# A change to a kernel

A Trainium2 kernel in raw Bass. Each change is traced through the code before it is run; then its result is given, and at the end why.

## The inputs

From the reference program:

~~~python
D_MODEL = 1024
BATCH = 1
SEQ = 512
DEPTH = 1
DEC_BATCH = 8
DEC_SEQ = 1
PAST_LEN = 256
PAGE_SIZE = 128
HEAD_DIM = 64
H_FOX = 8
H_NSA = 8
H_KV = 2
GQA_GROUP = H_NSA // H_KV
W_FOX = H_FOX * HEAD_DIM
W_NSA = H_NSA * HEAD_DIM
W_KV = H_KV * HEAD_DIM
D_FF = 2816
CMP_STRIDE = 16
CMP_LEN = 32
CMP_RATIO = CMP_LEN // CMP_STRIDE
CMP_HIDDEN = HEAD_DIM
SLC_LEN = 64
SLC_TOPN = 16
WINDOW = 512
ROPE_THETA = 10000.0
Q_BLOCK = 128
EPS = 1e-6
NEG = -1e30
FORCE_SCORE = 1e4
N_PAGES = PAST_LEN // PAGE_SIZE
N_POOL = (5 * DEC_BATCH * N_PAGES + 3) // 4
WIN_BUF = min(WINDOW, PAST_LEN)
IN_SPLITS = (W_FOX, W_FOX, W_FOX, H_FOX, W_NSA, 6 * W_KV, 3 * H_NSA)
IN_COLS = W_FOX * 3 + H_FOX + W_NSA + 6 * W_KV + 3 * H_NSA
kernel_name = 'hymba_fox_nsa_macaron_decode_step'
~~~

The reference program's inputs, by name, type and shape:

~~~text
x_prompt: float32 [1, 512, 1024]
x_sample: float32 [8, 1, 1024]
cache_fox_kv: float32 [1, 20, 128, 2, 8, 64]
cache_fox_logf: float32 [1, 20, 128, 8]
cache_nsa_kv: float32 [1, 20, 128, 4, 2, 64]
state_nsa_win_kv: float32 [1, 8, 256, 2, 2, 64]
page_table: int32 [8, 2]
g_ffn1_pre: float32 [1, 1024]
w_ffn1_gate: float32 [1, 1024, 2816]
w_ffn1_up: float32 [1, 1024, 2816]
w_ffn1_down: float32 [1, 2816, 1024]
g_ffn1_post: float32 [1, 1024]
g_mix_pre: float32 [1, 1024]
w_in: float32 [1, 1024, 2848]
b_fox_f: float32 [1, 8]
w_cmpk_1: float32 [1, 2048, 64]
w_cmpk_2: float32 [1, 64, 64]
pe_cmpk: float32 [1, 32, 64]
w_cmpv_1: float32 [1, 2048, 64]
w_cmpv_2: float32 [1, 64, 64]
pe_cmpv: float32 [1, 32, 64]
g_fox_out: float32 [1, 512]
g_nsa_out: float32 [1, 512]
w_out: float32 [1, 1024, 1024]
g_mix_post: float32 [1, 1024]
g_ffn2_pre: float32 [1, 1024]
w_ffn2_gate: float32 [1, 1024, 2816]
w_ffn2_up: float32 [1, 1024, 2816]
w_ffn2_down: float32 [1, 2816, 1024]
g_ffn2_post: float32 [1, 1024]
~~~

## The kernel

This version passes the check below. Parts that the changes do not touch are left out, as marked.

~~~python
from contextlib import ExitStack
import numpy as np
import concourse.bass as bass
from concourse import mybir
F32 = mybir.dt.float32
F32R = mybir.dt.float32r
BF16 = mybir.dt.bfloat16
I32 = mybir.dt.int32
ALU = mybir.AluOpType
ACT = mybir.ActivationFunctionType
AX = mybir.AxisListType
P = 128
D_MODEL, SEQ, DEC, PAST, PAGE = 1024, 512, 8, 256, 128
TOK = SEQ + DEC
HALF = TOK // 2
DH, HF, HN, HKV = 64, 8, 8, 2
D_FF = 2816
CMP_STRIDE, CMP_LEN = 16, 32
THETA, EPS, NEG = 10000.0, 1e-6, -1e30
KT = D_MODEL // P
# ... lines 21 to 24 left out
NPG = PAST // PAGE
NPAGE = DEC * NPG
N_POOL = (5 * NPAGE + 3) // 4
NEWK = PAST + 1
N_CMP = (SEQ - CMP_LEN) // CMP_STRIDE + 1
N_CMP_S = (PAST - CMP_LEN) // CMP_STRIDE + 1
XLEN = SEQ + DEC * PAST + CMP_LEN
N_WIN = (XLEN - CMP_LEN) // CMP_STRIDE + 1
KCMP = NEWK + N_CMP_S
ROWS = DEC * HF
WARM = (34, 28, 20)
# ... lines 36 to 50 stand in the diff
ROPED = ("nq", "cmpk", "slck", "wink")
AUXED = ROPED + ("fg", "fv", "slcv", "winv")
# ... lines 53 to 55 left out
CONSTS = [("ident", P), ("ones", P), ("rot", P), ("cos", TOK), ("sin", TOK), ("cmask", P), ("cok", P),
          ("pick", 4 * ROWS), ("is_h", HF), ("is_b", DEC), ("is_kv", HKV), ("eps", 2),
          ("causal", P), ("sel", HF * P)]
GAINS = ["ffn1_pre", "ffn1_post", "mix_pre", "out", "mix_post", "ffn2_pre", "ffn2_post"]
FFN_ITEMS = 2 * FT + 2 * 2 * KT
IT_PROJ = FFN_ITEMS
IT_OUT = IT_PROJ + NPROJ
# ... lines 63 to 79 left out
def transfers():
    out, k = [], 0
    for f in (1, 2):
        part = []
# ... lines 84 to 106 left out
        self.kind, self.g, self.size, before, gates = phase
# ... lines 108 to 122 left out
def layer_kernel(nc, I, O):
    with ExitStack() as ctx:
        made = {}
        def sem(name):
            if name not in made:
                made[name] = ctx.enter_context(nc.semaphore(name))
            return made[name]
# ... lines 130 to 135 left out
        def since(name, stage, n):
            each, stages = signals[name]
            return n + each * stages.index(stage)
# ... lines 139 to 141 left out
        class Region:
            def __init__(self, start, size):
                self.at, self.end = start, start + size
            def put(self, name, shape, dt):
                here = self.at
                size = int(np.prod(shape[1:])) * (2 if dt == BF16 else 4)
                self.at += -(-size // 32) * 32
                assert self.at <= self.end, (name, self.at, self.end)
                return nc.alloc_sbuf_tensor_at(name, shape, dt, offset=here)
        cc, ncol = const_columns()
        kept = cc["causal"][0]
        tile_b = TOK * 4
# ... lines 154 to 165 left out
        fk_new = fixed.put("fk_new", [P, 4, DEC], F32)
        nk_new = fixed.put("nk_new", [P, 2, DEC], F32)
        fq_new = fixed.put("fq_new", [P, 4, DEC], F32)
        nq_new = fixed.put("nq_new", [P, 4, DEC], F32)
# ... lines 170 to 174 left out
        XH = dense.put("XH", [P, KT, TOK], F32R)
        xl0 = dense.at
        XL = dense.put("XL", [P, KT, TOK], F32R)
        w_at = dense.at
        RAW = dense.put("RAW", [P, 2, 2, KT * P], F32)
        WH = dense.put("WH", [P, 2, KT * P], F32R)
        WL = dense.put("WL", [P, 2, KT * P], F32R)
# ... lines 182 to 193 left out
        OT = att.put("OT", [P, 8, TOK], F32)
# ... lines 195 to 197 left out
        f0 = att.at
# ... lines 199 to 206 left out
        r0 = att.at
# ... lines 208 to 221 left out
        QBN = att.put("QBN", [P, DEC * 32], F32)
# ... lines 223 to 241 left out
        KF = [at(f"KF{n}", [P, 4, NEWK], kf0 + kf_b * n if n < 5 else xh0 + 32768 + kf_b * (n - 5))
# ... lines 243 to 260 left out
        QBF = at("QBF", [P, 4, DEC * 32], f0)
        PCT = at("PCT", [P, 2, SEQ], f0 + 4096)
        KW = at("KW", [P, DEC, NEWK], f0 + 8192)
        VS = at("VS", [P, NPAGE, P], f0 + 8192 + 4 * DEC * NEWK)
        KD = at("KD", [P, DEC, NEWK], t0)
# ... lines 266 to 272 stand in the diff
            a, b = cc[name]
            return C[:, a:b]
        ident, ones = const("ident"), const("ones")
        cos, sin = const("cos"), const("sin")
        def gain(name, t):
            n = KT * GAINS.index(name) + t
            return gains[:, n:n + 1]
        def halves(slot):
            return ps[:, 2 * slot:2 * slot + 2, 0:HALF]
        def two(ap):
            return ap.rearrange("p (a n) -> p a n", a=2)
# ... lines 284 to 287 left out
        def view(ap, start, dims):
            return bass.AP(ap.tensor, ap.offset + start, [list(ap.ap[0])] + dims)
# ... lines 290 to 305 left out
        used = sem("items_used")
# ... lines 307 to 367 left out
        def _(sp):
# ... lines 369 to 419 left out
            for n in (0, 1):
                for odd in (0, 1):
                    part = slice(64 * odd, 64 * odd + 64)
# ... lines 423 to 449 left out
            sp.wait_ge(sem("cmp_cleared"), HKV)
# ... lines 451 to 466 left out
            sp.wait_ge(sem("cmp_hid"), 2)
# ... lines 468 to 471 left out
            for g in range(NPAGE):
# ... lines 473 to 477 left out
            sp.dma_start(KW[:, :, 0:PAST], I["win_k"]).then_inc(sem("kw_in"), 16)
            for g in range(NPAGE):
# ... lines 480 to 487 stand in the diff
            sp.wait_ge(sem("kf_scored"), 1)
            sp.dma_start(VW[:, :, :], I["win_v"]).then_inc(sem("vw_in"), 16)
# ... lines 490 to 496 left out
        def _(act):
            split, split_behind = splitter(act, "hi")
            def finished(s, t, par, number):
                if number is None or number >= 2:
                    act.wait_ge(sem("acc"), since("acc", s, t - 1))
                nc.scalar.activation(SQ[:, par, :], row(Y, t), ACT.Square).then_inc(sem("ysq"), 1)
                act.wait_ge(sem("ysq"), since("ysq", s, t + 1))
                g = KT * GAINS.index(POST[s])
                col = gains[:, bass.ds(t + g, 1)] if number is None else gains[:, t + g:t + g + 1]
                nc.scalar.activation(row(Y, t), row(Y, t), ACT.Copy, scale=col).then_inc(sem("yg"), 1)
            def rstd(s, kind, factor, dst, done):
                if s == "0":
                    nc.scalar.preload_act_table_set("natural_log_exp_and_others")
                act.wait_ge(sem(kind), since(kind, s, 1))
                e = 1 if factor == 4 else 0
                nc.scalar.activation(two(ST[:, 0, :]), halves(2), ACT.Ln, scale=factor / D_MODEL,
                                     bias=const("eps")[:, e:e + 1]).then_inc(sem(kind + "_ln"), 1)
                act.wait_ge(sem(kind + "_ln"), since(kind + "_ln", s, 1))
                nc.scalar.activation(dst, ST[:, 0, :], ACT.Exp, scale=-0.5).then_inc(sem(done), 1)
            def operands(s, name, arrived):
                for t in range(KT):
                    arrived(t)
                    nc.scalar.activation(XH[:, t, :], H[:, t, :], ACT.Copy, scale=gain(name, t)).then_inc(
                        sem("xhi"), 1)
                    nc.scalar.activation(Y[:, t, :], H[:, t, :], ACT.Square).then_inc(sem("hsq"), 1)
# ... lines 522 to 553 left out
            def arrived(t):
# ... lines 555 to 562 left out
            def stacks(j):
# ... lines 564 to 575 left out
                else:
                    for g in range(HKV):
                        part = slice(64 * g, 64 * g + 64)
# ... lines 579 to 606 left out
            def softplus():
# ... lines 608 to 611 left out
                nc.scalar.activation(LF[3][32:40, :], LF[2][32:40, :], ACT.Ln,
                                     bias=ones[32:40, 0:1]).then_inc(sem("lf_ln"), 1)
# ... lines 614 to 634 left out
            def pair_out(t):
# ... lines 636 to 638 left out
                nc.scalar.copy(OT[:, t, 0:SEQ], ps[:, 6 + t % 2, :]).then_inc(sem("att_out"), 1)
# ... lines 640 to 645 left out
            def exponentials(m):
                act.wait_ge(sem("att_max"), m + 1)
                for v in (2 * m, 2 * m + 1):
# ... lines 649 to 651 left out
                    nc.scalar.activation(weights(v)[:, 0:W], ps[:, score_bank(v), 0:W], ACT.Exp,
                                         bias=row_max[:, v:v + 1], accum_out=row_sum[:, v:v + 1]).then_inc(
                        sem("att_exp"), 1)
# ... lines 655 to 660 stand in the diff
                        act.wait_ge(sem("cmp_hid"), n + 1)
                        for kv in range(HKV):
                            c = kv * N_SEG
                            q = nc.scalar.copy(HID[64 * kv:64 * kv + 64, n, :], ps[0:64, 4 + n, c:c + N_WIN])
                        q.then_inc(sem("hid_first"), 1)
                elif m == AT_CMP_KV:
                    act.wait_ge(sem("cmp_kv"), 1)
                    for kv in range(HKV):
                        for half in range(2):
                            nc.scalar.copy(KC[64 * half:64 * half + 64, kv, :], ps[64 * kv:64 * kv + 64, 4, 0:32])
                    nc.scalar.copy(kc_new[:, :], ps[:, 4, 32:160]).then_inc(sem("kc_out"), 1)
                elif m == AT_CMP_BACK:
                    act.wait_ge(sem("cmp_back"), 1)
                    nc.scalar.copy(PCT[:, 0, :], ps[:, 4, :]).then_inc(sem("cmp_pct0"), 1)
                elif m == AT_NSA_KEYS:
                    act.wait_ge(sem("d_scored"), 1)
                    nc.scalar.copy(SC[1][:, :], ps[0:ROWS, 4, 0:KCMP]).then_inc(sem("sn_out"), 1)
                elif m == AT_TURN:
                    act.wait_ge(sem("d_turned"), 1)
                    act.wait_ge(sem("pz_cleared"), 1)
                    for n in range(3):
                        for g in range(NPG):
# ... lines 683 to 688 stand in the diff
                    nc.scalar.activation(HG[:, :, :], HG[:, :, :], ACT.Exp, scale=GELU[1]).then_inc(
                        sem("gelu_exp"), 1)
                elif m == AT_CMP_SCORES + 2:
                    act.wait_ge(sem("cmp_shift"), 1)
                    nc.scalar.activation(SCM[:, :, :, :], SCM[:, :, :, :], ACT.Exp).then_inc(sem("cmp_exp"), 1)
                elif m == AT_FOX_KEYS + 1:
                    act.wait_ge(sem("d_max"), 1)
                    decode_exp(0, 0, 0, NEWK)
                elif m == AT_NSA_KEYS + 1:
                    act.wait_ge(sem("d_max"), 2)
# ... lines 699 to 704 stand in the diff
                    if m == 2:
                        ropes_free()
# ... lines 707 to 716 left out
                for t in tiles:
                    pair_out(t)
# ... lines 719 to 744 stand in the diff
                finished("b", t, t % 2, t)
            after("b", "ffn2_pre")
            ffn(1, "c")
            after("c", None)
            for t in range(KT):
                act.wait_ge(sem("mixed"), since("mixed", "c", t + 1))
                act.dma_start(O["y"][:, t, :], H[:, t, :]).then_inc(sem("y_stored"), 16)
        @block.vector
        def _(dve):
            split, split_behind = splitter(dve, "lo")
# ... lines 755 to 759 left out
            def low(s, name, t):
                dve.wait_ge(sem("xhi"), since("xhi", s, t + 1))
                src = OT if s == "o" else H
                nc.vector.scalar_tensor_tensor(out=XL[:, t, :], in0=src[:, t, :], scalar=gain(name, t),
                                               in1=XH[:, t, :], op0=ALU.mult, op1=ALU.subtract).then_inc(
                    sem("xlo"), 1)
            def token_rstd(s):
                dve.wait_ge(sem("hsq"), since("hsq", s, KT))
                link(nc.vector.tensor_tensor(Y[:, 4:6, :], Y[:, 4:6, :], Y[:, 6:8, :], ALU.add))
                nc.vector.tensor_tensor(Y[:, 4, :], Y[:, 4, :], Y[:, 5, :], ALU.add).then_inc(
                    sem("hacc"), 1)
                dve.wait_ge(sem("rstd"), since("rstd", s, 1))
            def after(s, name):
                dve.wait_ge(sem("yrstd"), since("yrstd", s, 1))
                for t in range(KT + 2):
                    if t < KT:
                        dve.wait_ge(sem("yg"), since("yg", s, t + 1))
                        if t >= 2:
                            dve.wait_ge(sem("mixed"), since("mixed", s, t - 1))
                        nc.vector.tensor_tensor(UT[:, t % 2, :], Y[:, t, :], GT[:, 0, :], ALU.mult).then_inc(
                            sem("normed"), 1)
                    if 1 <= t <= KT:
                        dve.wait_ge(sem("normed"), since("normed", s, t))
# ... lines 783 to 918 left out
                dve.wait_ge(sem("att_scored"), v + 2)
# ... lines 920 to 930 left out
            def guest(m):
                if m == AT_HIDDEN:
                    for n in (0, 1):
                        dve.wait_ge(sem("hid_first"), n + 1)
                        for kv in range(HKV):
                            c, part = kv * N_SEG + 1, slice(64 * kv, 64 * kv + 64)
# ... lines 937 to 963 left out
                elif m == AT_CMP_BACK:
                    dve.wait_ge(sem("cmp_back"), 2)
# ... lines 966 to 973 left out
                elif m == AT_VALUES:
                    dve.wait_ge(sem("d_pv"), 1)
                    for a in (0, 1):
                        part = slice(ROWS * a, ROWS * a + ROWS)
# ... lines 978 to 980 left out
                    for a in (0, 1):
                        part = slice(ROWS * a, ROWS * a + ROWS)
# ... lines 983 to 985 left out
                elif m == AT_DECODED:
                    dve.wait_ge(sem("d_ot"), 2)
                    for g in (0, 1):
                        for j in (0, 1):
                            q = nc.vector.tensor_copy(
                                OT[64 * j:64 * j + 64, 4 * g:4 * g + 4, SEQ:TOK],
                                view(ps[0:DH, 4, :], g * ROWS + j, [[2, 4], [HF, DEC]]))
                    q.then_inc(sem("o_all"), 1)
            def follow(m):
                if m == AT_HIDDEN:
                    for n in (0, 1):
                        q = nc.vector.tensor_scalar(HID[:, n, 0:N_WIN - 1], HID[:, n, 0:N_WIN - 1],
                                                    HID[:, n, N_WIN - 1:N_WIN], None, ALU.add)
                    link(q)
                    link(nc.vector.tensor_tensor(HG[:, :, :], HID[:, :, 0:N_WIN - 1], HID[:, :, 0:N_WIN - 1],
                                                 ALU.mult))
                elif m == AT_HIDDEN + 1:
                    link(nc.vector.tensor_scalar(HG[:, :, :], HG[:, :, :], GELU[0], 1.0, ALU.mult, op1=ALU.add))
                    link(nc.vector.tensor_tensor(HG[:, :, :], HG[:, :, :], HID[:, :, 0:N_WIN - 1], ALU.mult),
                         "gelu_arg")
                elif m == AT_HIDDEN + 3:
                    dve.wait_ge(sem("gelu_exp"), 1)
                    link(nc.vector.tensor_scalar(HG[:, :, :], HG[:, :, :], 1.0, None, ALU.add))
                    link(nc.vector.reciprocal(HG[:, :, :], HG[:, :, :]))
                    nc.vector.tensor_tensor(HID[:, :, 0:N_WIN - 1], HID[:, :, 0:N_WIN - 1], HG[:, :, :],
                                            ALU.mult).then_inc(sem("cmp_gelu"), 1)
                elif m == AT_CMP_SCORES:
                    nc.vector.reduce_max(cmax[:, :, :], SCM[:, :, :, :], AX.X).then_inc(sem("cmp_max"), 1)
                elif m == AT_PICK:
                    link(nc.vector.reduce_sum(picked[:, :], GB[:, :, :], AX.X))
                    dve.wait_ge(sem("lf_in"), 16 * NPAGE)
                    link(nc.vector.tensor_copy(LFS[:, PAST:NEWK], picked[:, 3:4]))
                    link(nc.vector.tensor_tensor_scan(CUMS[:, :], view(ones[0:ROWS, :], 0, [[0, NEWK]]), LFS[:, :],
# ... lines 1019 to 1035 stand in the diff
                    link(nc.vector.reciprocal(csum[:, :, :], csum[:, :, :]))
                    nc.vector.tensor_tensor(cinv[:, :, :], view(gates[:, :, :], 0, [[24, QT], [3, HN]]),
                                            csum[:, :, :], ALU.mult).then_inc(sem("cmp_inv"), 1)
                elif m == AT_FOX_KEYS:
                    nc.vector.reduce_max(dmax[:, 0:1], SC[0][:, :], AX.X, negate=True).then_inc(sem("d_max"), 1)
                elif m == AT_FOX_KEYS + 2:
                    dve.wait_ge(sem("d_exp"), 1)
                    link(nc.vector.reciprocal(dinv[:, 0:1], dsum[:, 0:1]))
                    link(nc.vector.tensor_scalar(SC[0][:, :], SC[0][:, :], dinv[:, 0:1], None, ALU.mult), "d_p")
                elif m == AT_NSA_KEYS - 1:
                    dve.wait_ge(sem("kd_in"), 16 * NPAGE)
                    nc.vector.tensor_copy(KD[:, :, PAST], nk_new[:, 0, :])
                    dve.wait_ge(sem("kw_in"), 16)
                    nc.vector.tensor_copy(KW[:, :, PAST], nk_new[:, 1, :]).then_inc(sem("kdw_new"), 1)
                elif m == AT_NSA_KEYS:
                    dve.wait_ge(sem("sn_out"), 1)
                    nc.vector.reduce_max(dmax[:, 1:2], SC[1][:, 0:NEWK], AX.X, negate=True)
                    nc.vector.reduce_max(dmax[:, 2:3], SC[2][:, :], AX.X, negate=True)
                    nc.vector.reduce_max(dmax[:, 3:4], SC[1][:, NEWK:KCMP], AX.X, negate=True).then_inc(sem("d_max"), 1)
                elif m == AT_NSA_KEYS + 2:
                    dve.wait_ge(sem("d_exp"), 4)
                    link(nc.vector.reciprocal(dinv[:, 1:4], dsum[:, 1:4]))
                    for n, (buf, a, b) in ((1, (1, 0, NEWK)), (2, (2, 0, NEWK)), (3, (1, NEWK, KCMP))):
                        q = nc.vector.tensor_scalar(SC[buf][:, a:b], SC[buf][:, a:b], dinv[:, n:n + 1],
                                                    picked[:, n % 3:n % 3 + 1], ALU.mult, op1=ALU.mult)
                    link(q, "d_p")
                elif m == AT_NSA_KEYS + 3:
                    for n in range(3):
                        nc.vector.tensor_scalar(PN[:, n, :], const("is_b")[0:ROWS, :], SC[n][:, PAST:NEWK], None,
                                                ALU.mult)
                    link(nc.vector.memset(PCX[:, :, :], 0.0))
                    nc.vector.tensor_tensor(PCX[:, :, 0:N_CMP_S],
                                            view(SC[1][:, NEWK:KCMP], 0, [[0, DEC], [1, N_CMP_S]]),
                                            view(const("is_b")[0:ROWS, :], 0, [[1, DEC], [0, N_CMP_S]]),
                                            ALU.mult).then_inc(sem("d_pn"), 1)
                elif m == AT_VALUES:
# ... lines 1072 to 1077 stand in the diff
                        turn_out(dve, nc.vector.tensor_copy, 2 * (m - 3), "att_even_out")
                    if m < PAIRS:
# ... lines 1080 to 1086 left out
            project()
            dve.wait_ge(sem("lf_stored"), 16)
# ... lines 1089 to 1109 stand in the diff
                dve.wait_ge(used, IT_OUT + t + 1)
                nc.vector.tensor_copy(two(Y[:, t, :]), halves(t % 2)).then_inc(sem("ydone_b"), 1)
                split(IT_OUT + t + 2)
# ... lines 1113 to 1116 left out
        def _(pool):
            nc.gpsimd.memset(fg_new[:, :], 0.0)
            nc.gpsimd.memset(cumb[:, :], 0.0).then_inc(sem("new_cleared"), 1)
            def accumulate(s, t, par, number):
                if number == KT - 1:
                    return
                pool.wait_ge(sem("ysq"), since("ysq", s, t + 1))
# ... lines 1124 to 1126 left out
                pool.wait_ge(sem("acc"), since("acc", s, t))
                nc.gpsimd.tensor_tensor(ACC[:, :], ACC[:, :], SQ[:, par, :], ALU.add).then_inc(
                    sem("acc"), 1)
            def ffn(f, s):
                def body(st):
                    if st.kind == "gu":
                        pool.wait_ge(sem("hid_hi"), since("hid_hi", f, st.gate + 1))
# ... lines 1134 to 1138 left out
            def project():
                for j in range(NPROJ):
                    if TILES[j] in ROPED:
# ... lines 1142 to 1145 left out
                        nc.gpsimd.tensor_tensor(RC[:, :], TR[:, j % 4, :], cos, ALU.mult).then_inc(
                            sem("rope_cos"), 1)
# ... lines 1148 to 1159 stand in the diff
                        sem("cmp_scaled"), 1)
                    pool.wait_ge(sem("cmp_scaled"), 1)
# ... lines 1162 to 1172 stand in the diff
                        if unit(u)[3] < DVE_SCALES:
                            scale_p(pool, nc.gpsimd.tensor_scalar, u)
# ... lines 1175 to 1177 left out
            nc.gpsimd.memset(QBN[:, :], 0.0)
            pool.wait_ge(used, IT_OUT)
            for g in range(HKV):
# ... lines 1181 to 1186 stand in the diff
        @block.tensor
        def _(pe):
            def ready(k):
                pe.wait_ge(w_hi, k + 1)
                pe.wait_ge(w_lo, k + 1)
            def products(par, n, xh, xl, slot, first=True, last=True, kt0=0, arrived=None):
                for kt in range(n):
                    if arrived:
                        arrived(kt)
                    cols = slice(kt * P, kt * P + P)
                    for p, (w, x) in enumerate(((WH, xh), (WH, xl), (WL, xh))):
                        for half in (0, 1):
                            q = nc.tensor.matmul(ps[:, 2 * slot + half, 0:HALF], w[:, par, cols],
                                                 x[:, kt0 + kt, half * HALF:(half + 1) * HALF],
                                                 start=first and kt == 0 and p == 0,
                                                 stop=last and kt == n - 1 and p == 2)
                q.then_inc(used, 1)
            def all_partitions(src, slot, start=True, stop=True):
                for half in (0, 1):
                    q = nc.tensor.matmul(ps[:, 2 * slot + half, 0:HALF], ones,
                                         src[:, half * HALF:(half + 1) * HALF], start=start, stop=stop)
                return q
            def keep_warm(count, bank=7):
                for _ in range(count):
                    nc.tensor.matmul(ps[:, bank, :], cumb[:, 0:P], cumb[:, :], start=True, stop=True)
            def first_operands(s, kt):
                if kt >= KT - HSQ_PE:
# ... lines 1214 to 1216 left out
                    pe.wait_ge(sem("hsq"), since("hsq", s, t + 1))
                    all_partitions(Y[:, t, :], 2, start=t == 0, stop=False)
                pe.wait_ge(sem("xlo"), since("xlo", s, kt + 1))
            def token_squares(s, kt):
                if kt == HSS_AT:
                    pe.wait_ge(sem("hacc"), since("hacc", s, 1))
                    all_partitions(Y[:, HSQ_PE, :], 2, start=False).then_inc(sem("hss"), 1)
            def output_squares(s):
                pe.wait_ge(sem("acc"), since("acc", s, KT - 1))
# ... lines 1226 to 1228 left out
            def ffn(f, before, s):
                def body(st):
                    k = st.M * 2 + IT_F[f]
                    known = st.number
                    if st.kind == "gu":
# ... lines 1234 to 1237 left out
                        products(IT_F[f] % 2, KT, XH, XL, 0,
                                 arrived=(lambda kt: first_operands(before, kt)) if first else None)
# ... lines 1240 to 1242 left out
                        products((IT_F[f] + 1) % 2, KT, XH, XL, 1,
                                 arrived=(lambda kt: token_squares(before, kt)) if first else None)
# ... lines 1245 to 1251 left out
                    for e in (0, 1):
                        arrived = None
                        if known == 0:
                            arrived = lambda kt, e=e: pe.wait_ge(sem("hid_lo"), since("hid_lo", f, hidden + e * n + kt + 1))
                        ready(k + e)
                        products((IT_F[f] + e) % 2, n, UH, UL, st.par, first=e == 0, last=e == 1, kt0=e * n,
                                 arrived=arrived)
# ... lines 1259 to 1312 left out
                                     skip_group_check=True).then_inc(sem("att_scored"), 1)
# ... lines 1314 to 1328 left out
                    pe.wait_ge(sem("att_out"), t - 1)
# ... lines 1330 to 1358 left out
                    q.then_inc(sem("cmp_hid"), 1)
# ... lines 1360 to 1382 left out
                    q.then_inc(sem("cmp_back"), 1)
# ... lines 1384 to 1392 left out
                pe.wait_ge(sem("kf_new"), 1)
# ... lines 1394 to 1430 left out
            def decode_values():
# ... lines 1432 to 1440 left out
                pe.wait_ge(sem("vs_in"), 16 * NPAGE)
# ... lines 1442 to 1460 left out
            def guest(m):
# ... lines 1462 to 1470 left out
                elif m == AT_PICK:
                    pick()
                elif m == AT_FOX_KEYS:
                    fox_keys()
                elif m == AT_NSA_KEYS:
                    nsa_keys_of_decode()
                elif m == AT_TURN:
                    turn_decode()
                elif m == AT_VALUES:
# ... lines 1480 to 1485 stand in the diff
                    pe.wait_ge(sem("hid_v_out"), 1)
                elif m == AT_CMP_KV:
                    pe.wait_ge(sem("kc_out"), 1)
                    pe.wait_ge(sem("vc_out"), 1)
                elif m == AT_CMP_SCORES:
                    pe.wait_ge(sem("cmp_rows_out"), 1)
                elif m == AT_CMP_BACK:
# ... lines 1493 to 1496 left out
                elif m == AT_FOX_KEYS:
                    pe.wait_ge(sem("sf_out"), 1)
                elif m == AT_NSA_KEYS:
                    pe.wait_ge(sem("sn_out"), 1)
                    pe.wait_ge(sem("sw_out"), 1)
                elif m == AT_TURN:
                    pe.wait_ge(sem("d_pz"), 1)
                    pe.wait_ge(sem("d_pnt"), 1)
                elif m == AT_VALUES:
# ... lines 1506 to 1511 stand in the diff
                        pe.wait_ge(sem("stack_hi"), of_kind(NPROJ, STACKED))
# ... lines 1513 to 1530 left out
            pe.wait_ge(sem("projected"), NPROJ)
            pe.wait_ge(sem("turned_out"), of_kind(NPROJ, ("fg", "fv", "slcv", "winv")))
# ... lines 1533 to 1548 stand in the diff
def positions():
    inv = (np.float32(THETA) ** (-np.arange(DH // 2, dtype=np.float32) / np.float32(DH // 2))).astype(np.float32)
    pos = np.concatenate([np.arange(SEQ), np.full(DEC, PAST)]).astype(np.float32)
    ang = np.tile(inv, P // (DH // 2))[:, None] * pos[None, :]
    rot = np.zeros((P, P), np.float32)
    for m in range(P):
        low = m % DH < DH // 2
        rot[m + (DH // 2 if low else -(DH // 2)), m] = -1.0 if low else 1.0
    return np.cos(ang).astype(np.float32), np.sin(ang).astype(np.float32), rot
def constants():
# ... lines 1559 to 1571 left out
        for part in range(3):
            sel[32 * part + h, h, :] = -1.0
    values = {
# ... lines 1575 to 1578 left out
        "eps": np.tile([EPS, 4 * EPS], (P, 1)),
# ... lines 1580 to 1583 left out
def lay_out(x):
# ... lines 1585 to 1592 left out
    cols = [get("g_" + n)[0].reshape(KT, P).T for n in ("ffn1_pre", "ffn1_post", "mix_pre")]
    cols.append(np.concatenate([get("g_fox_out")[0], get("g_nsa_out")[0]]).reshape(KT, P).T)
    cols += [get("g_" + n)[0].reshape(KT, P).T for n in ("mix_post", "ffn2_pre", "ffn2_post")]
    bias = np.zeros((P, 1), np.float32)
    bias[32:32 + HF, 0] = get("b_fox_f")[0]
    out["gains"] = np.concatenate(cols + [bias], axis=1)
    for f in (1, 2):
# ... lines 1600 to 1602 left out
        for g, size in enumerate(GROUPS):
            part = items(down[r:r + size * P])
# ... lines 1605 to 1609 left out
    kv = nq + HN * DH
# ... lines 1611 to 1667 left out
~~~

## The check

Each version is built for the chip and then run in the instruction-level simulator with its race detector on. The run must end, and the outputs must be finite and agree with the reference within bounds. A version can fail by a data race, a semaphore race, a deadlock, NaN or inf, wrong values, a read of memory that it has not written, or a refusal by the build. The simulator fills memory that was never written with NaN and refuses most reads of bytes that still belong to an earlier tile. The race detector takes semaphore waits and drains, with what follows from them, as order. Queue order serves between TensorE's matmuls and transposes, except in the row-tile case below; on another engine it does not order a compute instruction's write after an earlier compute instruction's read, whatever the distance. It also counts as data races, when nothing orders them, two engines on one PSUM bank and 32-partition quadrant, reads included; two matmuls from different row tiles of one tiling mode into one bank and quadrant; and two Pool instructions in which different Q7 cores both read or both write the same 16 partitions, the cores being counted from each operand's start partition. A wait on an engine's compute instruction covers its earlier compute instructions. Most reads of SBUF or PSUM bytes last written under another tensor's name are refused, padding included.

## Change 1, to the kernel above

~~~diff
--- before.py
+++ after.py
@@ -36,15 +36,15 @@
 HSQ_PE, HSS_AT = 4, 2
 DVE_SCALES = 2
 KF_ORDER = (0, 4, 1, 5, 2, 6, 3, 7)
-AT_HIDDEN, AT_CMP_KV, AT_CMP_SCORES, AT_CMP_BACK = 11, 15, 17, 25
-AT_PICK, AT_FOX_KEYS, AT_NSA_KEYS, AT_TURN, AT_VALUES, AT_DECODED = 18, 22, 26, 30, 34, 37
+AT_HIDDEN, AT_CMP_KV, AT_CMP_SCORES, AT_CMP_BACK = 14, 18, 20, 27
+AT_PICK, AT_FOX_KEYS, AT_NSA_KEYS, AT_TURN, AT_VALUES, AT_DECODED, AT_SUMS = 19, 22, 25, 29, 32, 35, 40
 X_PAGES = SEQ // PAGE + NPAGE + 1
 N_SEG = X_PAGES * PAGE // CMP_STRIDE
 SEGS = CMP_STRIDE // 2
 X_DIMS = [[X_PAGES * 2 * PAGE, HKV], [2 * PAGE, X_PAGES], [CMP_STRIDE, PAGE // CMP_STRIDE]]
 GELU = (0.044715, -1.5957691216057308)
 GUESTS = (AT_HIDDEN, AT_CMP_KV, AT_CMP_SCORES, AT_CMP_BACK, AT_PICK, AT_FOX_KEYS, AT_NSA_KEYS, AT_TURN, AT_VALUES,
-          AT_DECODED)
+          AT_DECODED, AT_SUMS)
 TILES = (["fg"] + ["fq"] * 4 + ["fk"] * 4 + ["fv"] * 4
          + ["nq"] * 4 + ["cmpk", "slck", "wink", "cmpv", "slcv", "winv"])
 NPROJ = len(TILES)
@@ -266,7 +266,7 @@
         on = Region(t0, 4 * tile_b)
         OR = on.put("OR", [P, 2, TOK], F32)
         OACC = on.put("OACC", [P, 2, TOK], F32)
-        osq = Region(r0, 4 * tile_b)
+        osq = Region(f0 + 8192, 3 * tile_b)
         OSQ = osq.put("OSQ", [P, 3, TOK], F32)
         ps = ctx.enter_context(nc.psum_tensor("ps", [P, 8, 512], F32))
         def const(name):
@@ -480,8 +480,9 @@
                 sp.dma_start(VS[:, g, :],
                              I["nsa_v"][bass.ds(page[g], 1)].rearrange("a p n -> p (a n)")
                              ).then_inc(sem("vs_in"), 16)
-            sp.wait_ge(sem("cmp_back"), 2)
-            for g in range(NPAGE):
+            for g in (*range(8, NPAGE), *range(8)):
+                if g == 0:
+                    sp.wait_ge(sem("cmp_back"), 2)
                 sp.dma_start(VF[g // 8][:, g % 8, :],
                              I["fox_v"][bass.ds(page[g], 1)].rearrange("a p n -> p (a n)")
                              ).then_inc(sem("vf_in"), 16)
@@ -655,6 +656,20 @@
             def decode_exp(n, buf, a, b):
                 nc.scalar.activation(SC[buf][:, a:b], SC[buf][:, a:b], ACT.Exp, bias=dmax[:, n:n + 1],
                                      accum_out=dsum[:, n:n + 1]).then_inc(sem("d_exp"), 1)
+            def output_square(t):
+                dst = OACC[:, t // 4, :] if t % 4 == 0 else OSQ[:, t % 4 - 1, :]
+                nc.scalar.activation(dst, OT[:, t, :], ACT.Square).then_inc(sem("osq"), 1)
+            def output_log(g):
+                act.wait_ge(sem("oss"), g + 1)
+                nc.scalar.activation(two(OR[:, g, :]), halves(2), ACT.Ln, scale=1.0 / 512,
+                                     bias=const("eps")[:, 0:1]).then_inc(sem("oss_ln"), 1)
+            def output_rstd(g):
+                act.wait_ge(sem("oss_ln"), g + 1)
+                nc.scalar.activation(OR[:, g, :], OR[:, g, :], ACT.Exp, scale=-0.5).then_inc(sem("orstd"), 1)
+            def output_high(t):
+                act.wait_ge(sem("onormed"), t + 1)
+                nc.scalar.activation(XH[:, t, :], OT[:, t, :], ACT.Copy, scale=gain("out", t)).then_inc(
+                    sem("xhi"), 1)
             def guest(m):
                 if m == AT_HIDDEN:
                     for n in (0, 1):
@@ -683,6 +698,8 @@
                             q = nc.scalar.copy(view(PZ[n][:, g, :], 0, [[128, 2], [40, 4], [1, HF]]),
                                                view(ps[:, 4, :], (n * NPG + g) * ROWS, [[32, 2], [HF, 4], [1, HF]]))
                     q.then_inc(sem("d_pz"), 1)
+                elif m == AT_SUMS:
+                    output_log(0)
             def follow(m):
                 if m == AT_HIDDEN + 2:
                     act.wait_ge(sem("gelu_arg"), 1)
@@ -699,6 +716,28 @@
                     decode_exp(1, 1, 0, NEWK)
                     decode_exp(2, 2, 0, NEWK)
                     decode_exp(3, 1, NEWK, KCMP)
+                elif m == AT_DECODED + 1:
+                    act.wait_ge(sem("o_all"), 1)
+                    act.wait_ge(sem("att_out"), 5)
+                    output_square(0)
+                    output_square(1)
+                elif m == AT_DECODED + 2:
+                    output_square(2)
+                    output_square(3)
+                elif m == AT_DECODED + 3:
+                    output_square(4)
+                elif m == AT_SUMS:
+                    output_rstd(0)
+                    act.wait_ge(sem("att_out"), 6)
+                    act.wait_ge(sem("oacc"), 3)
+                    output_square(5)
+                elif m in (AT_SUMS + 1, AT_SUMS + 2):
+                    split(IT_OUT + m - AT_SUMS - 1)
+                elif AT_SUMS + 4 <= m < AT_SUMS + 8:
+                    output_high(m - AT_SUMS - 4)
+                elif m == AT_SUMS + 8:
+                    act.wait_ge(sem("att_out"), 7)
+                    output_square(6)
             def attention():
                 tiles = list(range(8))
                 for m in range(PAIRS + 3):
@@ -719,26 +758,12 @@
             project()
             nc.scalar.preload_act_table_set("natural_log_exp_and_others")
             attention()
-            split(IT_OUT)
-            split(IT_OUT + 1)
-            act.wait_ge(sem("o_all"), 1)
             act.wait_ge(sem("att_out"), 8)
-            for g in (0, 1):
-                for t in range(4):
-                    dst = OACC[:, g, :] if t == 0 else OSQ[:, t - 1, :]
-                    if g == 1 and t > 0:
-                        act.wait_ge(sem("oacc"), t)
-                    nc.scalar.activation(dst, OT[:, 4 * g + t, :], ACT.Square).then_inc(sem("osq"), 1)
-            for g in (0, 1):
-                act.wait_ge(sem("oss"), g + 1)
-                nc.scalar.activation(two(OR[:, g, :]), halves(2 + g), ACT.Ln, scale=1.0 / 512,
-                                     bias=const("eps")[:, 0:1]).then_inc(sem("oss_ln"), 1)
-                act.wait_ge(sem("oss_ln"), g + 1)
-                nc.scalar.activation(OR[:, g, :], OR[:, g, :], ACT.Exp, scale=-0.5).then_inc(sem("orstd"), 1)
-            for t in range(8):
-                act.wait_ge(sem("onormed"), t + 1)
-                nc.scalar.activation(XH[:, t, :], OT[:, t, :], ACT.Copy, scale=gain("out", t)).then_inc(
-                    sem("xhi"), 1)
+            output_square(7)
+            output_log(1)
+            output_rstd(1)
+            for t in range(4, 8):
+                output_high(t)
             for t in range(KT):
                 split(IT_OUT + t + 2)
                 act.wait_ge(sem("ydone_b"), t + 1)
@@ -1019,17 +1044,15 @@
                                                       0.0, ALU.mult, ALU.add))
                 elif m == AT_PICK + 1:
                     dve.wait_ge(sem("qb_cleared"), 1)
-                    for h in range(HF):
-                        part = slice(64 * (h % 2), 64 * (h % 2) + 64)
-                        kv = slice(64 * (h // 4), 64 * (h // 4) + 64)
-                        nc.vector.tensor_copy(view(QBF[part, h // 2, :], h, [[128, 2], [40, 4]]),
-                                              view(fq_new[part, h // 2, :], 0, [[4, 2], [1, 4]]))
-                        q = nc.vector.tensor_copy(view(QBN[kv, :], h, [[128, 2], [40, 4]]),
-                                                  view(nq_new[part, h // 2, :], 0, [[4, 2], [1, 4]]))
+                    for odd in (0, 1):
+                        part = slice(64 * odd, 64 * odd + 64)
+                        nc.vector.tensor_copy(view(QBF[part, :, :], odd, [[DEC * 32 + 2, 4], [128, 2], [40, 4]]),
+                                              view(fq_new[part, :, :], 0, [[DEC, 4], [4, 2], [1, 4]]))
+                        for kv in range(HKV):
+                            q = nc.vector.tensor_copy(
+                                view(QBN[64 * kv:64 * kv + 64, :], 4 * kv + odd, [[2, 2], [128, 2], [40, 4]]),
+                                view(nq_new[part, 2 * kv:2 * kv + 2, :], 0, [[DEC, 2], [4, 2], [1, 4]]))
                     q.then_inc(sem("qb_filled"), 1)
-                    for n in range(DEC):
-                        q = nc.vector.tensor_copy(KF[n][:, :, PAST], fk_new[:, :, KF_ORDER[n]])
-                    q.then_inc(sem("kf_new"), 1)
                 elif m == AT_CMP_SCORES + 3:
                     dve.wait_ge(sem("cmp_exp"), 1)
                     link(nc.vector.reduce_sum(csum[:, :, :], SCM[:, :, :, :], AX.X))
@@ -1072,6 +1095,10 @@
                     nc.vector.reduce_sum(OS[:, 0, :], view(EF[:, :, :, :], 0, [[1, DH], [DH, 2 * HF]]), AX.X)
                     nc.vector.reduce_sum(OS[:, 1, :], view(EN[:, :, :, :], 0, [[1, DH], [DH, 2 * HKV]]),
                                          AX.X).then_inc(sem("d_o"), 1)
+                elif m in (AT_SUMS + 2, AT_SUMS + 3):
+                    split(IT_OUT + m - AT_SUMS - 2)
+                elif AT_SUMS + 5 <= m < AT_SUMS + 9:
+                    low("o", "out", m - AT_SUMS - 5)
             def attention():
                 for m in range(PAIRS + 3):
                     if m >= 3 and m not in GUESTS:
@@ -1089,21 +1116,12 @@
             dve.wait_ge(sem("lf_new"), 1)
             dve.wait_ge(sem("turned_out"), of_kind(NPROJ, ("fg", "fv", "slcv", "winv")))
             attention()
-            split(IT_OUT)
-            split(IT_OUT + 1)
-            for g in (0, 1):
-                for t in range(1, 4):
-                    dve.wait_ge(sem("osq"), 4 * g + t + 1)
-                    if g + t > 1:
-                        dve.wait_ge(sem("oacc"), 3 * g + t - 1)
-                    nc.vector.tensor_tensor(OACC[:, g, :], OACC[:, g, :], OSQ[:, t - 1, :], ALU.add).then_inc(
-                        sem("oacc"), 1)
-            for t in range(9):
+            for t in range(4, 9):
                 if t < 8:
-                    dve.wait_ge(sem("orstd"), t // 4 + 1)
-                    nc.vector.tensor_tensor(OT[:, t, :], OT[:, t, :], OR[:, t // 4, :], ALU.mult).then_inc(
+                    dve.wait_ge(sem("orstd"), 2)
+                    nc.vector.tensor_tensor(OT[:, t, :], OT[:, t, :], OR[:, 1, :], ALU.mult).then_inc(
                         sem("onormed"), 1)
-                if t:
+                if t > 4:
                     dve.wait_ge(sem("onormed"), t)
                     low("o", "out", t - 1)
             for t in range(KT):
@@ -1148,12 +1166,17 @@
             def by_row(t):
                 return view(t[:, :, :], 0, [[HN, QT], [1, HN], [0, 32]])
             def follow(m):
-                if m == AT_CMP_SCORES:
+                if m == AT_PICK - 2:
+                    pool.wait_ge(sem("att_scored"), 4 * HF)
+                    nc.gpsimd.memset(QBF[:, :, :], 0.0).then_inc(sem("qb_cleared"), 1)
+                    pool.wait_ge(sem("cmp_hid"), 2)
+                    for n in range(DEC):
+                        q = nc.gpsimd.tensor_copy(KF[n][:, :, PAST], fk_new[:, :, KF_ORDER[n]])
+                    q.then_inc(sem("kf_new"), 1)
+                elif m == AT_CMP_SCORES:
                     pool.wait_ge(sem("cmp_max"), 1)
                     nc.gpsimd.tensor_tensor(SCM[:, :, :, :], SCM[:, :, :, :], by_row(cmax), ALU.subtract).then_inc(
                         sem("cmp_shift"), 1)
-                    pool.wait_ge(sem("att_scored"), 4 * HF)
-                    nc.gpsimd.memset(QBF[:, :, :], 0.0).then_inc(sem("qb_cleared"), 1)
                 elif m == AT_CMP_SCORES + 4:
                     pool.wait_ge(sem("cmp_inv"), 1)
                     nc.gpsimd.tensor_tensor(SCM[:, :, :, :], SCM[:, :, :, :], by_row(cinv), ALU.mult).then_inc(
@@ -1162,11 +1185,29 @@
                     nc.gpsimd.tensor_tensor(SCM[:, :, :, :], SCM[:, :, :, :],
                                             view(const("cok"), 0, [[32, QT], [0, HN], [1, 32]]), ALU.mult).then_inc(
                         sem("cmp_p"), 1)
-                elif m == AT_CMP_SCORES + 8:
+                elif m == AT_FOX_KEYS + 1:
                     pool.wait_ge(sem("kf_scored"), 1)
                     for n in range(3):
                         q = nc.gpsimd.memset(PZ[n][:, :, :], 0.0)
                     q.then_inc(sem("pz_cleared"), 1)
+                elif m == AT_DECODED + 2:
+                    output_sum(1)
+                    output_sum(2)
+                    output_sum(3)
+                elif m == AT_SUMS:
+                    output_sum(5)
+                elif AT_SUMS + 1 <= m < AT_SUMS + 5:
+                    t = m - AT_SUMS - 1
+                    pool.wait_ge(sem("orstd"), 1)
+                    nc.gpsimd.tensor_tensor(OT[:, t, :], OT[:, t, :], OR[:, 0, :], ALU.mult).then_inc(
+                        sem("onormed"), 1)
+            def output_sum(t):
+                g, n = t // 4, t - t // 4
+                pool.wait_ge(sem("osq"), t + 1)
+                if n > 1:
+                    pool.wait_ge(sem("oacc"), n - 1)
+                nc.gpsimd.tensor_tensor(OACC[:, g, :], OACC[:, g, :], OSQ[:, t % 4 - 1, :], ALU.add).then_inc(
+                    sem("oacc"), 1)
             def attention():
                 for m in range(PAIRS):
                     for u in (2 * m, 2 * m + 1):
@@ -1181,6 +1222,7 @@
                 nc.gpsimd.memset(X[0:64, g, X_PAGES - 1, :, CMP_LEN:PAGE], 0.0).then_inc(sem("cmp_cleared"), 1)
             nc.gpsimd.memset(VCZ[:, :, :], 0.0).then_inc(sem("vc_cleared"), 1)
             attention()
+            output_sum(6)
             for t in range(KT):
                 accumulate("b", t, t % 2, t)
             ffn(1, "c")
@@ -1480,6 +1522,9 @@
                     decode_values()
                 elif m == AT_DECODED:
                     decoded()
+                elif m == AT_SUMS:
+                    pe.wait_ge(sem("oacc"), 3)
+                    all_partitions(OACC[:, 0, :], 2).then_inc(sem("oss"), 1)
             def emptied(m):
                 if m == AT_HIDDEN:
                     pe.wait_ge(sem("hid_k_out"), 1)
@@ -1506,6 +1551,8 @@
                     pe.wait_ge(sem("e_out"), 1)
                 elif m == AT_DECODED:
                     pe.wait_ge(sem("o_all"), 1)
+                elif m == AT_SUMS:
+                    pe.wait_ge(sem("oss_ln"), 1)
             def attention():
                 for m in range(PAIRS + 4):
                     if m == 16:
@@ -1533,16 +1580,39 @@
             pe.wait_ge(sem("cum_ready"), 1)
             pe.wait_ge(sem("bf_ready"), 1)
             attention()
-            for g in (0, 1):
-                pe.wait_ge(sem("oacc"), 3 * g + 3)
-                all_partitions(OACC[:, g, :], 2 + g).then_inc(sem("oss"), 1)
-            keep_warm(WARM[2], bank=0)
-            for t in range(KT):
+            def operand(t, kt):
+                if t == 0:
+                    pe.wait_ge(sem("xlo"), since("xlo", "o", kt + 1))
+                cols = slice(kt * P, kt * P + P)
+                for p, (w, x) in enumerate(((WH, XH), (WH, XL), (WL, XH))):
+                    for half in (0, 1):
+                        q = nc.tensor.matmul(ps[:, 2 * t + half, 0:HALF], w[:, (IT_OUT + t) % 2, cols],
+                                             x[:, kt, half * HALF:(half + 1) * HALF],
+                                             start=kt == 0 and p == 0, stop=kt == KT - 1 and p == 2)
+                return q
+            ready(IT_OUT)
+            operand(0, 0)
+            operand(0, 1)
+            pe.wait_ge(sem("oacc"), 5)
+            all_partitions(OACC[:, 1, :], 2, stop=False)
+            pe.wait_ge(sem("osq"), 8)
+            all_partitions(OSQ[:, 2, :], 2, start=False).then_inc(sem("oss"), 1)
+            operand(0, 2)
+            operand(0, 3)
+            ready(IT_OUT + 1)
+            for kt in range(4):
+                operand(1, kt)
+            for t, kt in ((0, 4), (0, 5), (1, 4), (0, 6)):
+                operand(t, kt)
+            operand(0, 7).then_inc(used, 1)
+            operand(1, 5)
+            operand(1, 6)
+            operand(1, 7).then_inc(used, 1)
+            for t in range(2, KT):
                 ready(IT_OUT + t)
                 if t >= 2:
                     pe.wait_ge(sem("ydone_b"), t - 1)
-                arrived = (lambda kt: pe.wait_ge(sem("xlo"), since("xlo", "o", kt + 1))) if t == 0 else None
-                products((IT_OUT + t) % 2, KT, XH, XL, t % 2, arrived=arrived)
+                products((IT_OUT + t) % 2, KT, XH, XL, t % 2)
             output_squares("b")
             keep_warm(WARM[1])
             ffn(1, "b", "c")
~~~

### Trace

1. The hunks, in order.
- Constants: HIDDEN 14, CMP_KV 18, CMP_SCORES 20, CMP_BACK 27; PICK 19, FOX_KEYS 22, NSA_KEYS 25, TURN 29, VALUES 32, DECODED 35, new AT_SUMS 40, also added to GUESTS.
- OSQ moves from r0 to f0+8192, with size 3*tile_b.
- SP loads VF pages 8..15 first; the wait on cmp_back now stands before page 0.
- ACT gains output_square, output_log, output_rstd and output_high (osq, oss_ln, orstd, xhi), a guest at AT_SUMS, follow branches at 36, 37, 38, 40, 41, 42, 44 to 48, and a shorter tail.
- DVE: the AT_PICK + 1 branch builds QBF and QBN with fewer copies and loses the KF column; new branches do split and low; the tail covers t = 4..8.
- Pool: QBF memset and KF column at AT_PICK - 2, PZ memset at AT_FOX_KEYS + 1, output_sum (oacc), normalisation of OT 0..3, output_sum(6) after the loop.
- PE: AT_SUMS guest and emptied, and a new start of the output projection in banks 0 to 5.

2. OSQ placement. tile_b = 520*4 = 2080, so OSQ needs 6240 bytes from f0+8192. KW stands there with 8*257*4 = 8224 bytes, so OSQ lies inside it. Can ACT overwrite KW while PE still reads it? The first OSQ write is output_square(1) at m = 36, after `act.wait_ge(sem("o_all"), 1)`. DVE raises o_all after `dve.wait_ge(sem("d_ot"), 2)`, a PE signal issued after the decode keys and values, and it covers the earlier PE work. OACC and OR at t0 over KD are ordered by the same chain. Closed for the printed users.

3. Sums by hand. ACT squares t = 0..7 in order, so osq reaches t+1. output_sum(t) for t = 1, 2, 3, 5, 6 gives n = 1, 2, 3, 4, 5, so oacc ends at 5. Slot 0 of OSQ is rewritten by square 5 after `act.wait_ge(sem("oacc"), 3)`. Square 7 writes slot 2, whose reader was sum 3, also covered. PE adds OACC[:, 1] after oacc 5 and OSQ[:, 2] after osq 8 into slot 2 (banks 4 and 5), stop=False then start=False, so the second adds to the first. Sound.

4. New QBF copies. Old: for head h, column c = h // 2, offset 256*c + h. New: offset odd + 258*c; with h = 2c + odd these agree. The last element is 1 + 774 + 128 + 120 = 1023, inside 4*256. QBN: 4*kv + odd + 2*i equals h, with the source row 2*kv + i = h // 2. The indices are right.

5. Does that branch still run? The copies stand under `elif m == AT_PICK + 1:` in DVE's follow. AT_PICK + 1 = 20. Earlier in the same chain stands `elif m == AT_CMP_SCORES:` with `nc.vector.reduce_max(cmax[:, :, :], SCM[:, :, :, :], AX.X)`, and AT_CMP_SCORES = 20. Between them is only `elif m == AT_PICK:` (19). The chain is unbroken in the printed lines, so for m = 20 Python takes the CMP_SCORES branch and never tests AT_PICK + 1. Before the change the values were 17 and 19, and both ran.

6. Consequence. `dve.wait_ge(sem("qb_cleared"), 1)`, all the QBF and QBN copies and `q.then_inc(sem("qb_filled"), 1)` are never emitted. No other printed line increments qb_filled. kf_new is now raised by Pool at m = 17, so it no longer stands in for the copies. The wait on qb_filled is in a left-out line. The natural place is before PE's decode scores, since the semaphore is separate from kf_new. With such a wait PE stops for ever at about AT_FOX_KEYS; without it PE would read an all-zero QBF and QBN.

7. Other coincidences in the same chain. DVE values: 14, 15, 17, 20, 19, 20, 23, 22, 24, 24, 25, 27, 28, 32, then 42, 43, 45 to 48. The second 24 is `elif m == AT_NSA_KEYS - 1:` (25 - 1), after `elif m == AT_FOX_KEYS + 2:` (22 + 2). The FOX branch wins, so the branch with `dve.wait_ge(sem("kd_in"), 16 * NPAGE)`, both PAST columns of KD and KW, and `.then_inc(sem("kdw_new"), 1)` is lost as well. Before, these were 24 and 25. So a second semaphore has no producer; its wait is also left out, but its only purpose is to hold PE before the key products of AT_NSA_KEYS.

8. If neither wait existed, KD[:, :, PAST] would never be written under that name, and PE would read it. Every reading of step 7 therefore ends in a failure, and the existence of the two dedicated semaphores points to waits.

9. Does the stall spread? With PE stopped at the FOX_KEYS guest, DVE follow at m = 22 emits `reduce_max(dmax[:, 0:1], SC[0]...)`, which depends on the scores; ACT at m = 23 waits for d_max 1. att_scored stops, so the softmax of later pairs stops too. Nothing downstream can raise qb_filled.

10. Remaining chains. ACT follow: 16, 22, 23, 26, 36, 37, 38, 40, 41, 42, 44 to 47, 48, all distinct. Pool: 17, 20, 24, 23, 37, 40, 41 to 44 among the printed ones; one Pool branch is left out. Guests: 14, 18, 20, 27, 19, 22, 25, 29, 32, 35, 40, distinct. These close.

11. Other new orders. Pool's KF column writes bytes that `KF[n][:, :, PAST]` names, after att_scored 32 and cmp_hid 2; the writers of fk_new and the other users of kf0 are left out. The early VF pages 8..15 drop the cmp_back wait; the addresses of VF are left out. Neither can be decided, and neither is needed. DVE low at m = 45 waits for xhi of the step before, raised at ACT's 44: ordered.

12. PSUM in the new projection: operand(0, ·) uses banks 0 and 1, operand(1, ·) banks 2 and 3, the sums banks 4 and 5, so no `first_mm` clears an open group; the Trainium skill says the clear covers only the bank written.

13. Weighing. Two DVE branches are unreachable on every schedule: AT_PICK + 1 equals AT_CMP_SCORES, and AT_NSA_KEYS - 1 equals AT_FOX_KEYS + 2. The first is met first, and it takes the only increment of qb_filled away. The forecast is a hang of PE at the decode key scores; a lesser possibility is wrong values or an unwritten read should the waits be absent.

Verdict before the run: it deadlocks (chance of passing: 3 in 100).

### Result

The version deadlocked.

~~~text
DeadlockException: Deadlock detected!
simulate(): machine quiescent with 19 timeline(s) still parked — deadlock:
  core 0 I-2032: parked on SemWait { wait: SyncWait { sync_type: semaphore, id: 173, ant_name: Some("att_turned"), wait_mode: sem_ge_imm, wait_value: Some(40), wait_reg: None }, receive_overhead_ns: 4 }
  core 0 I-3867: parked on SemWait { wait: SyncWait { sync_type: semaphore, id: 139, ant_name: Some("kf_scored"), wait_mode: sem_ge_imm, wait_value: Some(1), wait_reg: None }, receive_overhead_ns: 7 }
  core 0 I-4999: parked on SemWait { wait: SyncWait { sync_type: semaphore, id: 139, ant_name: Some("kf_scored"), wait_mode: sem_ge_imm, wait_value: Some(1), wait_reg: None }, receive_overhead_ns: 35 }
[cut]
~~~

## Trying a fix

Steps 5 to 7 found it. The message's kf_scored waits for 1 and att_turned for 40 are consumers behind the stopped key scores. Starting a fresh `if` at `AT_PICK + 1` (20) and `AT_NSA_KEYS - 1` (24) restores both lost branches and keeps the new schedule.

~~~diff
--- before.py
+++ after.py
@@ -1043,5 +1043,5 @@
                     link(nc.vector.tensor_tensor_scan(CUMS[:, :], view(ones[0:ROWS, :], 0, [[0, NEWK]]), LFS[:, :],
                                                       0.0, ALU.mult, ALU.add))
-                elif m == AT_PICK + 1:
+                if m == AT_PICK + 1:
                     dve.wait_ge(sem("qb_cleared"), 1)
                     for odd in (0, 1):
@@ -1066,5 +1066,5 @@
                     link(nc.vector.reciprocal(dinv[:, 0:1], dsum[:, 0:1]))
                     link(nc.vector.tensor_scalar(SC[0][:, :], SC[0][:, :], dinv[:, 0:1], None, ALU.mult), "d_p")
-                elif m == AT_NSA_KEYS - 1:
+                if m == AT_NSA_KEYS - 1:
                     dve.wait_ge(sem("kd_in"), 16 * NPAGE)
                     nc.vector.tensor_copy(KD[:, :, PAST], nk_new[:, 0, :])
~~~

At m = 20 DVE raises cmp_max and then fills QBF and QBN; at m = 24 it scales SC[0] and then writes the KD and KW columns. Each producer stands before its PE guest, at 22 and 25, and no other value now matches twice. What remains is risk from left-out lines: the addresses of VF and PZ under the moved loads and clears, and whether every loop reaches m = 48. The PZ clears and the later slots were hidden by the early stall. Chance of passing: 66 in 100.

The patched version passed the check.

The patched version passed in the simulator; it was not run on a chip. The pass confirms that the two `if` lines cure the fault: the lost copies and increments exist again, and nothing printed of the retiming is given up. It does not show which instruction stopped first: that both waits named in the message stand behind the stopped key scores is only likely, since PE's wait on `qb_filled` is left out. Neither `if` was run alone. Moving either slot to a free number is an untested alternative.

## Why change 1 failed

The rule comes from the code: an `elif` body runs only when no earlier test of its chain held. DVE's `follow` tests slot numbers that are fixed when the program is built, so a body that is passed over emits no instruction at all. Before the change distinct numbers protected the chain: 17 against 19, and 24 against 25. A chip would likely hang too, since the missing increments are absent from the program; not run.

The trace in hindsight. Step 5 decided it, with step 6 following the lost `qb_filled`. Step 7's second collision at 24 is real too, and in the patched version neither equality loses a branch.

Step 10 is false in "one Pool branch is left out": the diff's two pieces of Pool's `follow` and the two `cmp_scaled` lines between them print the whole chain, with values 17, 20, 24, 23, 37, 40 and 41 to 44, all distinct.

The forecast of a hang in step 6 rested on a left-out wait for `qb_filled`; steps 7 and 8 inferred one for `kdw_new`. The stuck `kf_scored` makes the first likely; the failing run stops before the second could show. Step 11's doubts about KF and VF are settled by the passing run for the simulator only.

To carry over. When slot constants in an `elif` chain are renumbered, evaluate every test of the chain, offsets included, and look for equal values: a later branch with an equal value is lost together with its semaphore increments.
